# A change to a kernel

A Trainium2 kernel in raw Bass. Each change is traced through the code before it is run; then its result is given, and at the end why.

## The inputs

From the reference program:

~~~python
D_MODEL = 1024
BATCH = 1
SEQ = 256
DEPTH = 2
CHUNK = 64
Q_BLOCK = 128
ROPE_THETA = 500000.0
HEAD_DIM = 64
MLA_HEADS = 8
DIFF_HEADS = 4
FOX_HEADS = 4
D_MIX = (MLA_HEADS + DIFF_HEADS + FOX_HEADS) * HEAD_DIM
MLA_Q_RANK = 384
MLA_KV_RANK = 256
MLA_NOPE = 64
MLA_ROPE = 32
MLA_V = HEAD_DIM
DIFF_QK = HEAD_DIM // 2
DIFF_V = HEAD_DIM
DIFF_ROT = DIFF_QK // 4
DIFF_W = DIFF_HEADS * HEAD_DIM
FOX_W = FOX_HEADS * HEAD_DIM
IN_SPLITS = (MLA_Q_RANK, MLA_KV_RANK, MLA_ROPE,
             DIFF_W, DIFF_W, DIFF_W,
             FOX_W, FOX_W, FOX_W, FOX_HEADS)
IN_COLS = MLA_Q_RANK + MLA_KV_RANK + MLA_ROPE + 3 * DIFF_W + 3 * FOX_W + FOX_HEADS
N_EXPERTS = 16
N_GROUPS = 4
GROUP_SIZE = N_EXPERTS // N_GROUPS
TOP_K = 2
D_EXPERT = 512
DEEPNORM_ALPHA = (2 * DEPTH) ** 0.25
DEEPNORM_BETA = (8 * DEPTH) ** -0.25
LN_EPS = 1e-5
RMS_EPS = 1e-6
NEG_INF = -1e30
F32 = jnp.float32
DEPTH_2 = 1
QBLK = 128
EPS = 1e-6
REC_HEADS = 4
REC_DK = 128
REC_DV = 128
ATT_HEADS = 8
def setup_inputs(seed=0):
    out = dict(first_inputs(seed))
    for name, value in second_inputs(seed + 1).items():
        if name != "x":
            out[name + "_2"] = value
    return out
def setup_inputs(seed=0):
    import zlib
    import numpy as np
    out = dict(_drawn_inputs(seed))
    spreads = {}
    factors = {'mla_q_norm_g': 8.0,
     'mla_kv_norm_g': 3.451,
     'diff_lam_k1': 3.684,
     'diff_subln_g': 2.792,
     'norm1_g_2': 3.137,
     'norm2_g_2': 5.682,
     'lb_logits_2': 6.311,
     'rec_out_g_2': 8.0,
     'q_norm_g_2': 8.0,
     'k_norm_g_2': 8.0,
     'idx_k_norm_g_2': 3.944,
     'idx_k_norm_b_2': 5.08,
     'attn_out_g_2': 8.0,
     'b_rg_2': 6.687,
     'b_re_2': 8.0}
    for name, (base, spread) in spreads.items():
        noise = np.random.default_rng([zlib.crc32(name.encode()), seed]).standard_normal(out[name].shape)
        drawn = base * np.exp(spread * noise) if base else spread * noise
        out[name] = jnp.asarray(drawn.astype(out[name].dtype))
    for name, factor in factors.items():
        out[name] = (out[name] * factor).astype(out[name].dtype)
    return out
~~~

## The kernel

This version passes the check below. Parts that the changes do not touch are left out, as marked.

~~~python
from contextlib import ExitStack, contextmanager
import math
import numpy as np
import concourse.bass as bass
from concourse import mybir
F32 = mybir.dt.float32
I32 = mybir.dt.int32
U32 = mybir.dt.uint32
ALU = mybir.AluOpType
ACT = mybir.ActivationFunctionType
AX = mybir.AxisListType.X
P = 128
SEQ = 256
TILES = SEQ // P
D = 1024
DC = D // P
DEPTH = 2
HEADS = 8
CHUNK = 64
NEG = -1e30
MLA_Q, MLA_KV, MLA_ROPE, MLA_NOPE = 384, 256, 32, 64
MLA_QK = MLA_NOPE + MLA_ROPE
DIFF_QK, DIFF_ROT, DIFF_HEADS = 32, 8, 4
FOX_HEADS = 4
HD = 64
# ... lines 26 to 31 left out
BUCKETS = 32
# ... lines 33 to 37 left out
CAP = 64
SLOT = 4096
SLOTS = 6
BANKS, BANK = 8, 512
TAB = {}
# ... lines 43 to 72 left out
    pair = (s // (2 * size) == t // (2 * size)) & (s // size % 2 == 0) & (t // size % 2 == 1)
# ... lines 74 to 80 left out
SCRATCH = {"mod": (6 * D,), "bias_rows": (HEADS * P * 2 * SEQ + 2 * SEQ,)}
def bucket_table():
    rel = np.arange(-(SEQ - 1), SEQ)
# ... lines 84 to 119 left out
    def send(self, eng, pairs):
        for dst, src in pairs:
            eng.dma_start(dst, src).then_inc(self.sem, 16)
        self.sent += len(pairs)
    def arrive(self, eng):
        eng.wait_ge(self.sem, 16 * self.sent)
def build(nc, a, scratch, outs, stop=None):
    ctx = ExitStack()
    with ctx:
        def sb(name, shape, dt=F32):
            return ctx.enter_context(nc.sbuf_tensor(name, shape, dt))
# ... lines 131 to 139 left out
        small = sb("small", [P, 512])
        index = sb("index", [P, 16], U32)
        crowded = sb("crowded", [P, 1], I32)
        ps = ctx.enter_context(nc.psum_tensor("ps", [P, BANKS, BANK], F32))
# ... lines 144 to 146 left out
        ident, upto, before, ones = (table(x) for x in ("ident", "upto", "before", "ones"))
# ... lines 148 to 189 left out
        small_loads = Small(ctx.enter_context(nc.semaphore("small_loads")))
# ... lines 191 to 193 left out
        def stage(*names):
            with ExitStack() as s:
                sems = [s.enter_context(nc.semaphore(x)) for x in names]
                with nc.Block(no_gpsimd_drain=True) as block:
                    yield sems, block
                for x in sems:
                    nc.sync.sem_clear(x)
        class Chain:
            def __init__(self, eng, sem):
                self.eng, self.sem, self.n = eng, sem, 0
            def __call__(self, ins):
                ins.then_inc(self.sem, 1)
                self.n += 1
                self.eng.wait_ge(self.sem, self.n)
        V, S, G, T = nc.vector, nc.scalar, nc.gpsimd, nc.tensor
        def bc(x, dims, at):
            return x.unsqueeze(at).broadcast_to(tuple(dims))
# ... lines 211 to 233 left out
                def _(act):
                    for b in range(0, banks, 2):
                        copy(act, b, act_copied, lambda o, i: S.activation(o, i, ACT.Copy))
                @block.vector
                def _(dve):
                    for b in range(1, banks, 2):
                        copy(dve, b, dve_copied, V.tensor_copy)
        def project_stage(xT, chunks, jobs, sync=None):
            with stage("group_done", "act_copied", "dve_copied") as ((group_done, act_copied, dve_copied), block):
                copied = (act_copied, dve_copied)
# ... lines 244 to 253 left out
                def _(sp):
                    ring.feed(sp, ring.used)
                    if sync is not None:
                        sync(sp)
                @block.tensor
                def _(pe):
                    for i, (u, lo, width, _) in enumerate(jobs):
                        w = ring.view(u, chunks)
                        pe.wait_ge(ring.landed[u % SLOTS], ring.landings(u))
                        for t in range(TILES):
                            if i >= BANKS // 2:
                                pe.wait_ge(copied[t], i - BANKS // 2 + 1)
                            for c in range(chunks):
                                last = T.matmul(ps[:, (TILES * i + t) % BANKS, 0:width],
# ... lines 268 to 270 left out
                            last.then_inc(sem, by)
                def copy(eng, t, op):
                    for i, (_, _, width, dst) in enumerate(jobs):
                        sem, value, _ = signals[i, t]
                        eng.wait_ge(sem, value)
                        op(dst(t), ps[:, (TILES * i + t) % BANKS, 0:width]).then_inc(copied[t], 1)
                @block.scalar
                def _(act):
                    copy(act, 0, lambda o, i: S.activation(o, i, ACT.Copy))
                @block.vector
# ... lines 281 to 287 stand in the diff
                    link = Chain(dve, chain)
                    for t in range(TILES):
# ... lines 290 to 405 stand in the diff
            link(V.tensor_copy(pos, positions_i[:, :]))
            turns = small[:, 96:176].rearrange("p (t c f) -> p t c f", t=TILES, c=2)
            a0, n0 = TAB["freq_mla"][0], (MLA_ROPE + DIFF_ROT) // 2
# ... lines 409 to 415 left out
            for t in range(TILES):
# ... lines 417 to 422 left out
                z = ang[:, t, 0, :]
                link(V.tensor_scalar(z, x, math.pi / 2, None, ALU.add))
# ... lines 425 to 441 stand in the diff
        router_w = par[:, 4948:5076].rearrange("p (c e) -> p c e", c=DC)
        cond, cond_silu = par[:, 5076:5084], par[:, 5084:5092]
        def par_at(names, name):
            at, n = names[name]
# ... lines 446 to 455 left out
        with stage("start", "cond_done") as ((start, cond_done), block):
            @block.sync
            def _(sp):
                sp.dma_start(h[:, :, :], a["x"][0].rearrange("(t p) n -> p t n", p=P)).then_inc(start, 16)
                sp.dma_start(tab[:, :], a["tab"]).then_inc(start, 16)
                ring.feed(sp, 0)
                sp.wait_ge(start, 80)
            @block.scalar
            def _(act):
                for dst, src in norm_pairs("ln1", a["ln_in_g"], a["ln_in_b"]):
                    act.dma_start(dst, src).then_inc(start, 16)
                with nc.allow_non_contiguous_dma("256 positions"):
                    act.dma_start(positions_i[:, :], a["positions"].rearrange("o (t p) -> p (o t)", p=P))\
                        .then_inc(start, 16)
            @block.gpsimd
            def _(pool):
                with nc.allow_non_contiguous_dma("1024 elements"):
                    pool_loads.send(pool, layer_pairs(0) + [
                        (cond, a["c_2"].rearrange("o (c p) -> p (o c)", p=P)),
                        (router_w, a["router_w"].rearrange("(c p) e -> p c e", p=P))])
# ... lines 476 to 479 left out
            def _(sp):
                pool_loads.arrive(sp)
            @block.scalar
            def _(act):
                S.activation(trig[:, :, :, :], ang, ACT.Sin).then_inc(sines, 1)
# ... lines 485 to 487 left out
                def _(sp):
                    sp.dma_start(outs[0].rearrange("(t p) n -> p t n", p=P), h[:, :, :]).then_inc(store, 16)
                    sp.wait_ge(store, 16)
# ... lines 491 to 572 left out
        def experts_stage(first, tokens, pairs):
# ... lines 574 to 592 left out
            with stage(*names) as (sems, block):
# ... lines 594 to 599 left out
                def _(pool):
                    pool_loads.send(pool, pairs)
                    pool_loads.arrive(pool)
# ... lines 603 to 733 left out
                def _(dve):
# ... lines 735 to 752 left out
                    with dve.Else():
# ... lines 754 to 759 left out
                        with dve.Fori(0, PAIRS) as i:
# ... lines 761 to 765 left out
                            dve.wait_ge(turned, i + 1)
                            V.tensor_copy(selT, ps[:, 7, 0:SEQ]).then_inc(selT_done, 1)
# ... lines 768 to 771 left out
                            dve.wait_ge(unit_used, i * SLOTS + (first + 6))
# ... lines 773 to 779 left out
        def turn_h(sync=None):
            turn_stage(lambda t, c: h[:, t, c * P:(c + 1) * P], DC, P, hT, sync)
# ... lines 782 to 788 stand in the diff
            return mix
        def modulation_stage(units, part):
            n = len(units)
            assert ring.used == units[0]
            first, ring.used = units[0], ring.after(units[-1])
            row = par[0:1, 0:n * 512]
            partial = par[:, 2 * D:4 * D].rearrange("p (i n) -> p i n", i=n)
            names = ("cond_done", "copied", "summed", "added")
            with stage(*names) as ((cond_done, copied, summed, added), block):
                @block.sync
                def _(sp):
                    ring.feed(sp, ring.used)
# ... lines 801 to 807 stand in the diff
                    for i, u in enumerate(units):
                        w = ring.view(u, DC)
                        pe.wait_ge(landed[u % SLOTS], ring.landings(u))
                        for c in range(DC):
                            g = c % 4
                            last = T.matmul(ps[32 * g:32 * g + 32, i, :], cond_silu[:, c:c + 1]
                                            .broadcast_to((P, 32)), w[:, c, :], start=c < 4, stop=c >= 4)
                        last.then_inc(unit_used, ring.after(u) - u)
                    for i in range(n):
                        pe.wait_ge(copied, i + 1)
                        T.matmul(ps[0:1, 4 + i, :], table("quarters"), partial[:, i, :], start=True, stop=True)\
                            .then_inc(summed, 1)
                @block.scalar
                def _(act):
                    S.activation(cond_silu, cond, ACT.Silu).then_inc(cond_done, 1)
                    for i, u in enumerate(units):
                        act.wait_ge(unit_used, ring.after(u))
                        S.activation(partial[:, i, :], ps[:, i, :], ACT.Copy).then_inc(copied, 1)
                @block.vector
                def _(dve):
                    for i in range(n):
                        dve.wait_ge(summed, i + 1)
                        x = row[:, 512 * i:512 * (i + 1)]
                        V.tensor_tensor(x, x, ps[0:1, 4 + i, :], ALU.add).then_inc(added, 1)
        def ada_pair(part):
            return [(par[0:1, 0:2048], a["b_ada_2"][0:1, 2048 * part:2048 * (part + 1)])]
# ... lines 834 to 837 left out
        p2 = lambda name: par_at(PAR2, name)
        mod_in = region(10 * D, 2, D)
# ... lines 840 to 850 left out
        for l in range(DEPTH):
# ... lines 852 to 858 left out
            base = TILES * IN1
            kv = region(base, TILES, HEADS, 128)
            qT, kT = region(base + 2048, HEADS, SEQ), region(base + 4096, HEADS, SEQ)
            prob, probT = region(base + 6144, HEADS, SEQ), region(base + 8192, TILES * HEADS, P)
# ... lines 863 to 868 left out
            q96 = region(base + 6144, TILES, HEADS, MLA_QK)
# ... lines 870 to 874 left out
            project_stage(cT[:, 3:5, :], 2, [(ukv, o, 512, lambda t, o=o: kv_flat[:, t, o:o + 512])
# ... lines 876 to 905 stand in the diff
            turn_stage(lambda t, i: z[:, t, d0 + 32 * i:d0 + 32 * i + 32], HEADS, DIFF_QK, qT)
            turn_stage(lambda t, i: z[:, t, d0 + 256 + 32 * i:d0 + 256 + 32 * i + 32], HEADS, DIFF_QK, kT,
                       send_ada(1))
            lam = small[:, 500:501]
            with stage("chain", "asked", "answered") as ((chain, asked, answered), block):
# ... lines 911 to 913 left out
                def _(dve):
                    link = Chain(dve, chain)
                    link(V.tensor_tensor(w, lams[:, :, 0, :], lams[:, :, 1, :], ALU.mult))
                    V.tensor_reduce(small[:, 192:194], w, AX, ALU.add).then_inc(asked, 1)
                    dve.wait_ge(answered, 1)
                    link(V.tensor_tensor(small[:, 196:197], small[:, 194:195], small[:, 195:196], ALU.subtract))
                    link(V.tensor_scalar(lam, small[:, 196:197], lam_init, None, ALU.add))
                @block.scalar
# ... lines 922 to 934 stand in the diff
            if ada:
                modulation_stage(ada[4:8], 1)
            rms_stage([(out8[:, t, 8:12, :], out8[:, t, 8:12, :], 1e-6, [bc(p1("sub_g"), (P, 4, HD), 1)])
                       for t in range(TILES)], region(base, 2048))
# ... lines 939 to 944 left out
            fox = region(base, TILES, FOX_HEADS, SEQ)
# ... lines 946 to 961 left out
                def _(act):
                    act.wait_ge(asked, 1)
                    S.activation(e, n, ACT.Exp).then_inc(answered, 1)
                    act.wait_ge(answered, 1)
                    S.activation(e, e, ACT.Ln, bias=1.0).then_inc(answered, 1)
            with stage("summed", "chain") as ((summed, chain), block):
                @block.tensor
                def _(pe):
                    T.matmul(ps[:, 0, 0:4], upto, log_f[:, 0, :], start=True, stop=True)
                    T.matmul(ps[:, 1, 0:4], ones, log_f[:, 0, :], start=True, stop=False)
                    T.matmul(ps[:, 1, 0:4], upto, log_f[:, 1, :], start=False, stop=True).then_inc(summed, 1)
                    for i in range(FOX_HEADS):
                        f = [log_f[:, t, i:i + 1].broadcast_to((P, P)) for t in range(TILES)]
                        row = ps[:, 2 + i, :]
                        T.matmul(row[:, 0:P], f[0], upto, start=True, stop=True)
                        T.matmul(row[:, P:SEQ], f[0], ones, start=True, stop=False)
                        T.matmul(row[:, P:SEQ], f[1], upto, start=False, stop=True).then_inc(summed, 1)
                @block.vector
                def _(dve):
                    link = Chain(dve, chain)
                    dve.wait_ge(summed, 1)
                    link(V.tensor_copy(cum, ps[:, 0:2, 0:4]))
                    for i in range(FOX_HEADS):
                        dve.wait_ge(summed, i + 2)
                        for t in range(TILES):
                            link(V.tensor_scalar(fox[:, t, i, :], ps[:, 2 + i, 0:SEQ], -1.0, cum[:, t, i:i + 1],
                                                 ALU.mult, ALU.add))
# ... lines 989 to 996 stand in the diff
            layer_norm_stage(1e-5, p1("ln1_g"), p1("ln1_b"), mix)
# ... lines 998 to 1002 left out
            with stage("scores") as ((scores,), block):
                @block.scalar
                def _(act):
                    S.activation(small[:, 0:32].rearrange("p (t e) -> p t e", t=TILES), ps[:, 0:2, 0:16],
                                 ACT.Sigmoid).then_inc(scores, 1)
# ... lines 1008 to 1014 left out
                return
# ... lines 1016 to 1031 stand in the diff
        project_stage(hT, DC, [(u, 0, min(512, IN2 - 512 * i), lambda t, i=i: z[:, t, 512 * i:min(512 * i + 512, IN2)])
                               for i, u in enumerate(plan2["in"])],
                      lambda sp: (small_loads.send(sp, [(logits[:, i, :], every(a["lb_logits_2"][i], 512))
                                                        for i in range(2)]), small_loads.arrive(sp)))
# ... lines 1036 to 1040 left out
        with stage("chain", "asked", "answered") as ((chain, asked, answered), block):
            @block.scalar
            def _(act):
                S.activation(k_rows, z[:, :, 512:1024], ACT.Sigmoid).then_inc(answered, 1)
                act.wait_ge(asked, 1)
                S.activation(logits, logits, ACT.Exp).then_inc(answered, 1)
                S.activation(z[:, :, 0:512], z[:, :, 0:512], ACT.Silu).then_inc(answered, 1)
                act.wait_ge(asked, 3)
                S.activation(z[:, :, 512:1024], z[:, :, 512:1024], ACT.Ln).then_inc(answered, 1)
# ... lines 1050 to 1066 left out
        for i in range(REC_HEADS):
            names = ("spanned", "grown", "spread_done", "paired", "chain", "masked", "summed")
            with stage(*names) as ((spanned, grown, spread_done, paired, chain, masked, summed), block):
                qT, kT = recT[:, 0, i, :], recT[:, 1, i, :]
# ... lines 1071 to 1132 left out
            def _(act):
                S.activation(z[:, :, 1536:2048], z[:, :, 1536:2048], ACT.Silu).then_inc(gated, 1)
# ... lines 1135 to 1140 left out
        buckets, rel = p2("buckets")[0:BUCKETS], p2("rel")[0:BUCKETS]
        with stage("spread_rows", "copied_rows", "stored") as ((spread_rows, copied_rows, stored), block):
            @block.tensor
            def _(pe):
                for i in range(HEADS):
                    T.matmul(ps[:, i, :], rel[:, i:i + 1].broadcast_to((BUCKETS, P)), buckets,
                             start=True, stop=True).then_inc(spread_rows, 1)
            @block.scalar
            def _(act):
                for i in range(HEADS):
                    act.wait_ge(spread_rows, i + 1)
                    S.activation(bias_rows[:, i, :], ps[:, i, :], ACT.Copy).then_inc(copied_rows, 1)
# ... lines 1153 to 1186 left out
            def _(act):
                act.wait_ge(moment, 1)
                S.activation(small[:, 22:24], small[:, 20:22], ACT.Sqrt).then_inc(rooted, 1)
        turn_stage(lambda t, i: z[:, t, 3584 + HD * i:3584 + HD * (i + 1)], HEADS, HD, iqT)
        turn_stage(lambda t, i: z[:, t, 4096:4160], 1, HD, ikT)
        with stage("scored", "chain") as ((scored, chain), block):
            @block.tensor
            def _(pe):
                for t in range(TILES):
                    for i in range(HEADS):
                        last = T.matmul(ps[:, 4 * t + i // 2, (i % 2) * SEQ:(i % 2 + 1) * SEQ],
                                        iqT[0:HD, i, t * P:(t + 1) * P], ikT[0:HD, 0, :], start=True, stop=True)
                    last.then_inc(scored, 1)
            @block.vector
            def _(dve):
                link = Chain(dve, chain)
                weighed = region(z_n + 2048, HEADS, SEQ)
                best = small[:, 0:8]
                for t in range(TILES):
                    dve.wait_ge(scored, t + 1)
# ... lines 1207 to 1210 left out
                    link(V.tensor_tensor(work[:, t, :], work[:, t, :], masks["chunk_mask"][:, t, :], ALU.add))
# ... lines 1212 to 1215 left out
                    bias = z[:, t, 0:HEADS * SEQ].rearrange("p (h k) -> p h k", k=SEQ)
                    link(V.tensor_tensor(bias, bias, bc(work[:, t, :], (P, HEADS, SEQ), 1), ALU.add))
        qT, kT, prob = (region(z_n + 2048 * i, HEADS, SEQ) for i in range(3))
        probT = room.rearrange("p (j q) -> p j q", q=P)
# ... lines 1220 to 1227 stand in the diff
            vector_stage(lambda link: link(V.tensor_copy(h[:, :, :], mixed)))
            finish_here()
            return
        norm_g, shift, scale = (region((4 + i) * D, D) for i in range(3))
# ... lines 1232 to 1236 left out
        def add_gated(gate, rows):
            def program(link):
                for t in range(TILES):
                    link(V.tensor_tensor(rows[:, t, :], rows[:, t, :], gate, ALU.mult))
                    link(V.tensor_tensor(h[:, t, :], h[:, t, :], rows[:, t, :], ALU.add))
# ... lines 1242 to 1248 stand in the diff
            base = 288
            @block.scalar
            def _(act):
                for t in range(TILES):
                    act.wait_ge(asked, 2 * t + 1)
                    S.activation(small[:, 24:28], small[:, 20:24], ACT.Exp).then_inc(answered, 1)
                    act.wait_ge(asked, 2 * t + 2)
                    S.activation(small[:, 29:30], small[:, 28:29], ACT.Exp).then_inc(answered, 1)
# ... lines 1257 to 1292 left out
    for name, value in given.items():
        value = _np.ascontiguousarray(value)
# ... lines 1295 to 1298 left out
    scratch = {n: nc.dram_tensor(f"scratch_{n}", s, F32, kind="Internal").ap() for n, s in SCRATCH.items()}
# ... lines 1300 to 1302 left out
~~~

## The check

Each version is built for the chip and then run in the instruction-level simulator with its race detector on. The run must end, and the outputs must be finite and agree with the reference within bounds. A version can fail by a data race, a semaphore race, a deadlock, NaN or inf, wrong values, a read of memory that it has not written, or a refusal by the build. The simulator fills memory that was never written with NaN and refuses most reads of bytes that still belong to an earlier tile. The race detector takes semaphore waits and drains, with what follows from them, as order. Queue order serves between TensorE's matmuls and transposes, except in the row-tile case below; on another engine it does not order a compute instruction's write after an earlier compute instruction's read, whatever the distance. It also counts as data races, when nothing orders them, two engines on one PSUM bank and 32-partition quadrant, reads included; two matmuls from different row tiles of one tiling mode into one bank and quadrant; and two Pool instructions in which different Q7 cores both read or both write the same 16 partitions, the cores being counted from each operand's start partition. A wait on an engine's compute instruction covers its earlier compute instructions. Most reads of SBUF or PSUM bytes last written under another tensor's name are refused, padding included.

## Change 1, to the kernel above

~~~diff
--- before.py
+++ after.py
@@ -281,7 +281,8 @@
                 def _(dve):
                     copy(dve, 1, V.tensor_copy)
         def layer_norm_stage(eps, gain, bias, mix=None):
-            with stage("chain", "rooted", "moment") as ((chain, rooted, moment), block):
+            names = ("chain", "rooted", "moment", "offset", "normed", "scaled")
+            with stage(*names) as ((chain, rooted, moment, offset, normed, scaled), block):
                 stats, mv = small[:, 0:24].rearrange("p (t s) -> p t s", t=TILES), small[:, 24:28]
                 @block.vector
                 def _(dve):
@@ -290,116 +291,175 @@
                         if mix is not None:
                             link(V.scalar_tensor_tensor(h[:, t, :], h[:, t, :], ALPHA, mix[:, t, :],
                                                         ALU.mult, ALU.add))
-                        for j in range(2):
-                            link(V.bn_stats(stats[:, t, 6 * j:6 * j + 6], h[:, t, 512 * j:512 * j + 512]))
+                        V.bn_stats(stats[:, t, 0:6], h[:, t, 0:512])
+                        link(V.bn_stats(stats[:, t, 6:12], h[:, t, 512:1024]))
                         link(V.bn_aggr(mv[:, 2 * t:2 * t + 2], stats[:, t, :]))
-                    V.tensor_scalar(small[:, 28:30], mv[:, 1:4:2], eps, None, ALU.add).then_inc(moment, 1)
-                    dve.wait_ge(rooted, 1)
-                    link(V.reciprocal(small[:, 32:34], small[:, 30:32]))
-                    for t in range(TILES):
-                        link(V.tensor_scalar(h[:, t, :], h[:, t, :], mv[:, 2 * t:2 * t + 1],
-                                             small[:, 32 + t:33 + t], ALU.subtract, ALU.mult))
-                        link(V.tensor_tensor(h[:, t, :], h[:, t, :], gain, ALU.mult))
-                        link(V.tensor_tensor(h[:, t, :], h[:, t, :], bias, ALU.add))
+                        V.tensor_scalar(small[:, 28 + t:29 + t], mv[:, 2 * t + 1:2 * t + 2], eps, None, ALU.add)\
+                            .then_inc(moment, 1)
+                    for t in range(TILES):
+                        dve.wait_ge(rooted, t + 1)
+                        link(V.reciprocal(small[:, 32 + t:33 + t], small[:, 30 + t:31 + t]))
+                        V.scalar_tensor_tensor(small[:, 34 + t:35 + t], mv[:, 2 * t:2 * t + 1], -1.0,
+                                               small[:, 32 + t:33 + t], ALU.mult, ALU.mult).then_inc(offset, 1)
+                    dve.wait_ge(normed, 1)
+                    link(V.tensor_tensor(h[:, 0, :], h[:, 0, :], gain, ALU.mult))
+                    link(V.tensor_tensor(h[:, 0, :], h[:, 0, :], bias, ALU.add))
                 @block.scalar
                 def _(act):
-                    act.wait_ge(moment, 1)
-                    S.activation(small[:, 30:32], small[:, 28:30], ACT.Sqrt).then_inc(rooted, 1)
+                    for t in range(TILES):
+                        act.wait_ge(moment, t + 1)
+                        S.activation(small[:, 30 + t:31 + t], small[:, 28 + t:29 + t], ACT.Sqrt).then_inc(rooted, 1)
+                    for t in range(TILES):
+                        act.wait_ge(offset, t + 1)
+                        S.activation(h[:, t, :], h[:, t, :], ACT.Identity, bias=small[:, 34 + t:35 + t],
+                                     scale=small[:, 32 + t:33 + t]).then_inc(normed, 1)
+                @block.gpsimd
+                def _(pool):
+                    pool.wait_ge(normed, 2)
+                    G.tensor_tensor(h[:, 1, :], h[:, 1, :], gain, ALU.mult).then_inc(scaled, 1)
+                    pool.wait_ge(scaled, 1)
+                    G.tensor_tensor(h[:, 1, :], h[:, 1, :], bias, ALU.add).then_inc(scaled, 1)
         def rms_stage(jobs, squares):
             with stage("chain", "rooted", "moment") as ((chain, rooted, moment), block):
+                at, places = 0, []
+                for x, *_ in jobs:
+                    places.append(slice(at, at + x.shape[1]))
+                    at += x.shape[1]
+                total = at
+                assert total <= 80
+                sums, means, roots, scales = (small[:, 80 * i:80 * i + total] for i in range(4))
                 @block.vector
                 def _(dve):
                     link = Chain(dve, chain)
-                    for i, (x, out, eps, factors) in enumerate(jobs):
-                        g, w = x.shape[1], x.shape[2]
-                        sq = squares[:, 0:g * w].rearrange("p (g w) -> p g w", g=g)
+                    for (x, out, eps, factors), g in zip(jobs, places):
+                        n, w = x.shape[1], x.shape[2]
+                        sq = squares[:, 0:n * w].rearrange("p (g w) -> p g w", g=n)
                         link(V.tensor_tensor(sq, x, x, ALU.mult))
-                        link(V.tensor_reduce(small[:, 0:g], sq, AX, ALU.add))
-                        V.tensor_scalar(small[:, 32:32 + g], small[:, 0:g], 1.0 / w, eps, ALU.mult, ALU.add)\
+                        link(V.tensor_reduce(sums[:, g], sq, AX, ALU.add))
+                        V.tensor_scalar(means[:, g], sums[:, g], 1.0 / w, eps, ALU.mult, ALU.add)\
                             .then_inc(moment, 1)
-                        dve.wait_ge(rooted, i + 1)
-                        link(V.reciprocal(small[:, 96:96 + g], small[:, 64:64 + g]))
-                        link(V.tensor_tensor(out, x, bc(small[:, 96:96 + g], (P, g, w), 2), ALU.mult))
+                    dve.wait_ge(rooted, 1)
+                    link(V.reciprocal(scales, roots))
+                    for (x, out, eps, factors), g in zip(jobs, places):
+                        n, w = x.shape[1], x.shape[2]
+                        if n == 1:
+                            link(V.scalar_tensor_tensor(out[:, 0], x[:, 0], scales[:, g], factors[0][:, 0],
+                                                        ALU.mult, ALU.mult))
+                            continue
+                        link(V.tensor_tensor(out, x, bc(scales[:, g], (P, n, w), 2), ALU.mult))
                         for f in factors:
                             link(V.tensor_tensor(out, out, f, ALU.mult))
                 @block.scalar
                 def _(act):
-                    for i, (x, *_) in enumerate(jobs):
-                        g = x.shape[1]
-                        act.wait_ge(moment, i + 1)
-                        S.activation(small[:, 64:64 + g], small[:, 32:32 + g], ACT.Sqrt).then_inc(rooted, 1)
+                    act.wait_ge(moment, len(jobs))
+                    S.activation(roots, means, ACT.Sqrt).then_inc(rooted, 1)
         def attend_stage(heads, dh, qT, kT, value, scale, bias, out, prob, probT, combine=None, sync=None):
-            mx, total = small[:, 0:heads], small[:, 8:8 + heads]
+            items = [(t, g) for t in range(TILES) for g in range(heads // 4)]
+            last_item = len(items)
+            weights = [prob[:, 4 * i:4 * i + 4, :] for i in range(2)]
+            weightsT = [probT[:, 8 * i:8 * i + 8, :] for i in range(2)]
+            less_max = [small[:, 4 * i:4 * i + 4] for i in range(2)]
+            total = [small[:, 8 + 4 * i:12 + 4 * i] for i in range(2)]
             names = ("scored", "chain", "ready", "weighed", "turned", "copied", "mixed_v", "written")
             with stage(*names) as ((scored, chain, ready, weighed, turned, copied, mixed_v, written), block):
                 if sync is not None:
                     block.sync(sync)
-                def scores(t):
-                    return ps[:, 4 * t:4 * t + heads // 2, :].rearrange("p b (j k) -> p (b j) k", j=2)
-                def turned_p(t):
-                    return ps[:, 4 * t:4 * t + (t + 1) * heads // 4, :].rearrange(
-                        "p b (h q) -> p (b h) q", q=P)
-                def result(t):
-                    return ps[:, 2 + t, 0:heads * HD].rearrange("p (h d) -> p h d", h=heads)
+                def scores(k):
+                    return ps[:, 2 * (k % 2):2 * (k % 2) + 2, :].rearrange("p b (j k) -> p (b j) k", j=2)
+                turned_p = ps[:, 4:6, :].rearrange("p b (h q) -> p (b h) q", q=P)
+                def result(k):
+                    return ps[:, 6 + k % 2, 0:4 * HD].rearrange("p (h d) -> p h d", h=4)
                 @block.tensor
                 def _(pe):
-                    for t in range(TILES):
+                    def score(k):
+                        t, g = items[k]
                         keys = (t + 1) * P
-                        for i in range(heads):
-                            last = T.matmul(scores(t)[:, i, 0:keys], qT[0:dh, i, t * P:(t + 1) * P],
-                                            kT[0:dh, i, 0:keys], start=True, stop=True)
+                        if k >= 2:
+                            pe.wait_ge(ready, k - 1)
+                        for i in range(4):
+                            last = T.matmul(scores(k)[:, i, 0:keys], qT[0:dh, 4 * g + i, t * P:(t + 1) * P],
+                                            kT[0:dh, 4 * g + i, 0:keys], start=True, stop=True)
                         last.then_inc(scored, 1)
-                    for t in range(TILES):
-                        pe.wait_ge(weighed, t + 1)
+                    score(0)
+                    score(1)
+                    for k, (t, g) in enumerate(items):
+                        pe.wait_ge(weighed, 4 * k + 4)
+                        if k:
+                            pe.wait_ge(copied, k)
                         for j in range(t + 1):
-                            for i in range(heads):
-                                last = T.transpose(turned_p(t)[:, j * heads + i, :],
-                                                   prob[:, i, j * P:(j + 1) * P], ident)
+                            for i in range(4):
+                                last = T.transpose(turned_p[:, 4 * j + i, :],
+                                                   weights[k % 2][:, i, j * P:(j + 1) * P], ident)
                         last.then_inc(turned, 1)
-                        pe.wait_ge(copied, t + 1)
-                        for i in range(heads):
+                        if k + 2 < last_item:
+                            score(k + 2)
+                        pe.wait_ge(copied, k + 1)
+                        if k >= 2:
+                            pe.wait_ge(written, k - 1)
+                        for i in range(4):
                             for j in range(t + 1):
-                                last = T.matmul(result(t)[:, i, :], probT[:, j * heads + i, :], value(j, i),
-                                                start=j == 0, stop=j == t)
+                                last = T.matmul(result(k)[:, i, :], weightsT[k % 2][:, 4 * j + i, :],
+                                                value(j, 4 * g + i), start=j == 0, stop=j == t)
                         last.then_inc(mixed_v, 1)
                 @block.scalar
                 def _(act):
-                    for t in range(TILES):
+                    def weigh(k):
+                        t, _ = items[k]
+                        act.wait_ge(ready, k + 1)
+                        if k >= 2:
+                            act.wait_ge(written, k - 1)
+                        for i in range(4):
+                            x = weights[k % 2][:, i, 0:(t + 1) * P]
+                            S.activation(x, x, ACT.Exp, bias=less_max[k % 2][:, i:i + 1],
+                                         accum_out=total[k % 2][:, i:i + 1]).then_inc(weighed, 1)
+                    weigh(0)
+                    for k, (t, _) in enumerate(items):
+                        if k + 1 < last_item:
+                            weigh(k + 1)
+                        act.wait_ge(turned, k + 1)
+                        if k >= 2:
+                            act.wait_ge(mixed_v, k - 1)
+                        n = 4 * (t + 1)
+                        S.activation(weightsT[k % 2][:, 0:n, :], turned_p[:, 0:n, :], ACT.Copy).then_inc(copied, 1)
+                @block.vector
+                def _(dve):
+                    link = Chain(dve, chain)
+                    def prepare(k):
+                        t, g = items[k]
                         keys = (t + 1) * P
-                        act.wait_ge(ready, t + 1)
-                        S.activation(prob[:, 0:heads, 0:keys], prob[:, 0:heads, 0:keys], ACT.Exp)\
-                            .then_inc(weighed, 1)
-                        act.wait_ge(turned, t + 1)
-                        if t:
-                            act.wait_ge(mixed_v, t)
-                        n = (t + 1) * heads
-                        S.activation(probT[:, 0:n, :], turned_p(t), ACT.Copy).then_inc(copied, 1)
-                @block.vector
-                def _(dve):
-                    link = Chain(dve, chain)
-                    for t in range(TILES):
-                        keys = (t + 1) * P
-                        s = prob[:, 0:heads, 0:keys]
-                        dve.wait_ge(scored, t + 1)
-                        if t:
-                            dve.wait_ge(turned, t)
-                        link(V.scalar_tensor_tensor(s, scores(t)[:, :, 0:keys], scale, bias(t, keys),
+                        s = weights[k % 2][:, :, 0:keys]
+                        dve.wait_ge(scored, k + 1)
+                        if k >= 2:
+                            dve.wait_ge(turned, k - 1)
+                        link(V.scalar_tensor_tensor(s, scores(k)[:, :, 0:keys], scale, bias(t, g, keys),
                                                     ALU.mult, ALU.add))
-                        link(V.tensor_reduce(mx, s, AX, ALU.max))
-                        V.tensor_tensor(s, s, bc(mx, (P, heads, keys), 2), ALU.subtract).then_inc(ready, 1)
-                        dve.wait_ge(weighed, t + 1)
-                        link(V.tensor_reduce(total, s, AX, ALU.add))
-                        link(V.reciprocal(total, total))
-                        dve.wait_ge(mixed_v, t + 1)
+                        V.tensor_reduce(less_max[k % 2], s, AX, ALU.max, negate=True).then_inc(ready, 1)
+                    prepare(0)
+                    prepare(1)
+                    for k, (t, g) in enumerate(items):
+                        if k + 2 < last_item:
+                            prepare(k + 2)
+                        dve.wait_ge(weighed, 4 * k + 4)
+                        link(V.reciprocal(total[k % 2], total[k % 2]))
+                        dve.wait_ge(mixed_v, k + 1)
                         if combine is None:
-                            link(V.tensor_tensor(out(t), result(t), bc(total, (P, heads, HD), 2), ALU.mult))
+                            last = V.tensor_tensor(out(t, g), result(k), bc(total[k % 2], (P, 4, HD), 2), ALU.mult)
                         else:
-                            combine(link, t, result(t), total)
+                            last = combine(link, t, g, result(k), total[k % 2])
+                        last.then_inc(written, 1)
         def vector_stage(program):
             with stage("chain") as ((chain,), block):
                 @block.vector
                 def _(dve):
                     program(Chain(dve, chain))
+        def two_tiles_stage(program):
+            with stage("dve_chain", "pool_chain") as ((dve_chain, pool_chain), block):
+                @block.vector
+                def _(dve):
+                    program(V, Chain(dve, dve_chain), 0)
+                @block.gpsimd
+                def _(pool):
+                    program(G, Chain(pool, pool_chain), 1)
         ang = small[:, 16:96].rearrange("p (t c f) -> p t c f", t=TILES, c=2)
         def trig_program(link):
             pos = small[:, 0:TILES]
@@ -425,17 +485,17 @@
                 link(V.tensor_scalar(y, z, math.pi, -two_pi, ALU.is_gt, ALU.mult))
                 link(V.tensor_tensor(z, z, y, ALU.add))
                 link(V.tensor_scalar(ang[:, t, :, :], ang[:, t, :, :], 3.1415925, -3.1415925, ALU.min, ALU.max))
-        def rope(link, x, heads, width, t, first, n, tmp):
+        def rope(on, link, x, heads, t, first, n, tmp):
             cos = bc(trig[:, t, 0, first:first + n], (P, heads, n), 1)
             sin = bc(trig[:, t, 1, first:first + n], (P, heads, n), 1)
             x1, x2 = x[:, :, 0:n], x[:, :, n:2 * n]
             y = tmp[:, 0:4 * heads * n].rearrange("p (i h n) -> p i h n", i=4, h=heads)
-            link(V.tensor_tensor(y[:, 0], x1, cos, ALU.mult))
-            link(V.tensor_tensor(y[:, 1], x2, sin, ALU.mult))
-            link(V.tensor_tensor(y[:, 2], x2, cos, ALU.mult))
-            link(V.tensor_tensor(y[:, 3], x1, sin, ALU.mult))
-            link(V.tensor_tensor(x1, y[:, 0], y[:, 1], ALU.subtract))
-            link(V.tensor_tensor(x2, y[:, 2], y[:, 3], ALU.add))
+            on.tensor_tensor(y[:, 0], x1, cos, ALU.mult)
+            on.tensor_tensor(y[:, 1], x2, sin, ALU.mult)
+            on.tensor_tensor(y[:, 2], x2, cos, ALU.mult)
+            link(on.tensor_tensor(y[:, 3], x1, sin, ALU.mult))
+            on.tensor_tensor(x1, y[:, 0], y[:, 1], ALU.subtract)
+            link(on.tensor_tensor(x2, y[:, 2], y[:, 3], ALU.add))
         PAR1 = {"ln1_g": (0, D), "ln1_b": (D, D), "ln2_g": (2 * D, D), "ln2_b": (3 * D, D), "q_g": (4096, 384),
                 "kv_g": (4480, 256), "sub_g": (4736, 64), "fox_b": (4800, 4), "lam": (4804, 128),
                 "router_b": (4932, 16)}
@@ -782,7 +842,7 @@
         def output_stage(units, pairs):
             oT = region(TILES * D, DC, SEQ)
             turn_stage(lambda t, c: mixed[:, t, c * P:(c + 1) * P], DC, P, oT,
-                       lambda sp: small_loads.send(sp, pairs))
+                       lambda sp: (small_loads.arrive(sp), small_loads.send(sp, pairs)))
             mix = region(0, TILES, D)
             project_stage(oT, DC, [(u, 0, 512, lambda t, i=i: mix[:, t, i * 512:(i + 1) * 512])
                                    for i, u in enumerate(units)], small_loads.arrive)
@@ -801,7 +861,6 @@
                     sp.wait_ge(added, n)
                     small_loads.send(sp, [(scratch["mod"][part * n * 512:(part + 1) * n * 512]
                                            .rearrange("(o n) -> o n", o=1), row)])
-                    small_loads.arrive(sp)
                 @block.tensor
                 def _(pe):
                     pe.wait_ge(cond_done, 1)
@@ -876,30 +935,28 @@
                                              for o in (0, 512)])
             k96 = region(base + 8192, TILES, HEADS, MLA_QK)
             tmp = region(base + 2048, 2048)
-            def rope_program(link):
+            def rope_program(on, link, t):
                 r0 = MLA_Q + MLA_KV
-                for t in range(TILES):
-                    rope(link, q96[:, t, :, MLA_NOPE:], HEADS, MLA_QK, t, 0, MLA_ROPE // 2, tmp)
-                    rope(link, z[:, t, r0:r0 + MLA_ROPE].unsqueeze(1), 1, MLA_ROPE, t, 0, MLA_ROPE // 2, tmp)
-                    link(V.tensor_copy(k96[:, t, :, 0:MLA_NOPE], kv[:, t, :, 0:MLA_NOPE]))
-                    link(V.tensor_copy(k96[:, t, :, MLA_NOPE:],
-                                       bc(z[:, t, r0:r0 + MLA_ROPE], (P, HEADS, MLA_ROPE), 1)))
-                    d0 = r0 + MLA_ROPE
-                    for o in (d0, d0 + 256):
-                        rope(link, z[:, t, o:o + 256].rearrange("p (h d) -> p h d", h=8), 8, DIFF_QK, t,
-                             MLA_ROPE // 2, DIFF_ROT // 2, tmp)
-            vector_stage(rope_program)
+                mine = tmp[:, 1024 * t:1024 * (t + 1)]
+                rope(on, link, q96[:, t, :, MLA_NOPE:], HEADS, t, 0, MLA_ROPE // 2, mine[:, 0:512])
+                rope(on, link, z[:, t, r0:r0 + MLA_ROPE].unsqueeze(1), 1, t, 0, MLA_ROPE // 2, mine[:, 512:576])
+                on.tensor_copy(k96[:, t, :, 0:MLA_NOPE], kv[:, t, :, 0:MLA_NOPE])
+                on.tensor_copy(k96[:, t, :, MLA_NOPE:], bc(z[:, t, r0:r0 + MLA_ROPE], (P, HEADS, MLA_ROPE), 1))
+                d0 = r0 + MLA_ROPE
+                rope(on, link, z[:, t, d0:d0 + 512].rearrange("p (h d) -> p h d", h=16), 16, t, MLA_ROPE // 2,
+                     DIFF_ROT // 2, mine[:, 576:832])
+            two_tiles_stage(rope_program)
             turn_stage(lambda t, i: q96[:, t, i, :], HEADS, MLA_QK, qT)
             ada = plan[l]["ada"]
             def send_ada(part):
-                return (lambda sp: small_loads.send(sp, ada_pair(part))) if ada else None
+                return (lambda sp: (small_loads.arrive(sp), small_loads.send(sp, ada_pair(part)))) if ada else None
             turn_stage(lambda t, i: k96[:, t, i, :], HEADS, MLA_QK, kT, send_ada(0))
             out8 = mixed.rearrange("p t (h d) -> p t h d", d=HD)
             masks = {n: table(n).rearrange("p (t k) -> p t k", t=TILES) for n in ("chunk_mask", "causal_mask")}
-            def chunk_bias(t, keys):
-                return bc(masks["chunk_mask"][:, t, 0:keys], (P, HEADS, keys), 1)
+            def chunk_bias(t, g, keys):
+                return bc(masks["chunk_mask"][:, t, 0:keys], (P, 4, keys), 1)
             attend_stage(HEADS, MLA_QK, qT, kT, lambda j, i: kv[:, j, i, MLA_NOPE:], MLA_QK ** -0.5, chunk_bias,
-                         lambda t: out8[:, t, 0:8, :], prob, probT, sync=small_loads.arrive)
+                         lambda t, g: out8[:, t, 4 * g:4 * g + 4, :], prob, probT, sync=small_loads.arrive)
             if ada:
                 modulation_stage(ada[0:4], 0)
             d0 = MLA_Q + MLA_KV + MLA_ROPE
@@ -922,13 +979,13 @@
                 def _(act):
                     act.wait_ge(asked, 1)
                     S.activation(small[:, 194:196], small[:, 192:194], ACT.Exp).then_inc(answered, 1)
-            def diff_combine(link, t, res, total):
-                both = region(base, HEADS, HD)
-                link(V.tensor_tensor(both, res, bc(total, (P, HEADS, HD), 2), ALU.mult))
+            def diff_combine(link, t, g, res, total):
+                both = region(base, 4, HD)
+                link(V.tensor_tensor(both, res, bc(total, (P, 4, HD), 2), ALU.mult))
                 pair = both.rearrange("p (h j) d -> p h j d", j=2)
-                odd = region(base + 512, DIFF_HEADS, HD)
+                odd = region(base + 512, 2, HD)
                 link(V.tensor_scalar(odd, pair[:, :, 1, :], lam, None, ALU.mult))
-                link(V.tensor_tensor(out8[:, t, 8:12, :], pair[:, :, 0, :], odd, ALU.subtract))
+                return V.tensor_tensor(out8[:, t, 8 + 2 * g:10 + 2 * g, :], pair[:, :, 0, :], odd, ALU.subtract)
             attend_stage(HEADS, DIFF_QK, qT, kT,
                          lambda j, i: z[:, j, d0 + 512 + (i // 2) * HD:d0 + 512 + (i // 2 + 1) * HD],
                          DIFF_QK ** -0.5, chunk_bias, None, prob, probT, diff_combine, small_loads.arrive)
@@ -989,8 +1046,8 @@
                             link(V.tensor_tensor(fox[:, t, i, :], fox[:, t, i, :], masks["causal_mask"][:, t, :],
                                                  ALU.add))
             attend_stage(FOX_HEADS, HD, qT, kT, lambda j, i: z[:, j, f0 + 512 + HD * i:f0 + 512 + HD * (i + 1)],
-                         HD ** -0.5, lambda t, keys: fox[:, t, :, 0:keys],
-                         lambda t: out8[:, t, 12:16, :], prob, probT, sync=small_loads.arrive)
+                         HD ** -0.5, lambda t, g, keys: fox[:, t, :, 0:keys],
+                         lambda t, g: out8[:, t, 12:16, :], prob, probT, sync=small_loads.arrive)
             if ada:
                 modulation_stage(ada[8:12], 2)
             mix = output_stage(plan[l]["out"], norm_pairs("ln1", a["ln1_g"][l], a["ln1_b"][l]))
@@ -1016,16 +1073,51 @@
         plan2 = plan[DEPTH]
         room = p2("room")
         z_n = TILES * IN2
-        def modulated_stage(gain, scale, shift, out, squares):
-            rms_stage([(h[:, t, :].unsqueeze(1), out[:, t, :].unsqueeze(1), 1e-6, [gain.unsqueeze(1)])
-                       for t in range(TILES)], squares)
-            def modulate(link):
-                for t in range(TILES):
-                    link(V.scalar_tensor_tensor(squares[:, 0:D], scale, 1.0, out[:, t, :], ALU.add, ALU.mult))
-                    link(V.tensor_tensor(out[:, t, :], squares[:, 0:D], shift, ALU.add))
-            vector_stage(modulate)
+        def modulated_stage(gain, scale, shift, out, squares, sync=None):
+            names = ("chain", "summed", "moment", "rooted", "pool_chain")
+            with stage(*names) as ((chain, summed, moment, rooted, pool_chain), block):
+                sums, means, roots, scales = (small[:, 2 * i:2 * i + 2] for i in range(4))
+                if sync is not None:
+                    sync(block)
+                @block.scalar
+                def _(act):
+                    for t in range(TILES):
+                        S.activation(squares[:, t, :], h[:, t, :], ACT.Square, accum_out=sums[:, t:t + 1])\
+                            .then_inc(summed, 1)
+                    act.wait_ge(moment, 1)
+                    S.activation(roots, means, ACT.Sqrt).then_inc(rooted, 1)
+                @block.vector
+                def _(dve):
+                    link = Chain(dve, chain)
+                    link(V.scalar_tensor_tensor(scale, scale, 1.0, gain, ALU.add, ALU.mult))
+                    dve.wait_ge(summed, TILES)
+                    V.tensor_scalar(means, sums, 1.0 / D, 1e-6, ALU.mult, ALU.add).then_inc(moment, 1)
+                    dve.wait_ge(rooted, 1)
+                    link(V.reciprocal(scales, roots))
+                    for t in range(TILES):
+                        link(V.scalar_tensor_tensor(out[:, t, :], h[:, t, :], scales[:, t:t + 1], scale,
+                                                    ALU.mult, ALU.mult))
+                    link(V.tensor_tensor(out[:, 0, :], out[:, 0, :], shift, ALU.add))
+                @block.gpsimd
+                def _(pool):
+                    pool.wait_ge(chain, 4)
+                    G.tensor_tensor(out[:, 1, :], out[:, 1, :], shift, ALU.add).then_inc(pool_chain, 1)
+        def biases(block):
+            buckets, rel = p2("buckets")[0:BUCKETS], p2("rel")[0:BUCKETS]
+            row = p2("room")[0:HEADS, 0:2 * SEQ]
+            @block.tensor
+            def _(pe):
+                T.matmul(ps[0:HEADS, 0, :], rel, buckets, start=True, stop=True).then_inc(bias_done, 1)
+            @block.sync
+            def _(sp):
+                sp.wait_ge(bias_done, 2)
+                small_loads.send(sp, [(scratch["bias"], row)])
+                small_loads.arrive(sp)
+            @block.gpsimd
+            def _(pool):
+                pass
         u_rows = region(6 * D, TILES, D)
-        modulated_stage(p2("norm_g"), mod_in[:, 1], mod_in[:, 0], u_rows, region(8 * D, TILES * D))
+        modulated_stage(p2("norm_g"), mod_in[:, 1], mod_in[:, 0], u_rows, region(8 * D, TILES, D))
         turn_stage(lambda t, c: u_rows[:, t, c * P:(c + 1) * P], DC, P, hT)
         z = region(0, TILES, IN2)
         logits = region(z_n + 4096, 2, 512)
@@ -1220,8 +1312,9 @@
         turn_stage(lambda t, i: z[:, t, 2048 + HD * i:2048 + HD * (i + 1)], HEADS, HD, qT)
         turn_stage(lambda t, i: z[:, t, 2560 + HD * i:2560 + HD * (i + 1)], HEADS, HD, kT)
         attend_stage(HEADS, HD, qT, kT, lambda j, i: z[:, j, 3072 + HD * i:3072 + HD * (i + 1)], HD ** -0.5,
-                     lambda t, keys: z[:, t, 0:HEADS * SEQ].rearrange("p (h k) -> p h k", k=SEQ)[:, :, 0:keys],
-                     lambda t: out8[:, t, 8:16, :], prob, probT)
+                     lambda t, g, keys: z[:, t, 0:HEADS * SEQ].rearrange("p (h k) -> p h k", k=SEQ)
+                     [:, 4 * g:4 * g + 4, 0:keys],
+                     lambda t, g: out8[:, t, 8 + 4 * g:12 + 4 * g, :], prob, probT)
         rms_stage([(out8[:, t, 8:16, :], out8[:, t, 8:16, :], 1e-6,
                     [p2("att_g").rearrange("p (h d) -> p h d", d=HD)]) for t in range(TILES)], region(z_n, 2048))
         if stop in ("mixed2",):
@@ -1242,7 +1335,7 @@
             vector_stage(program)
         moe_rows = region(8 * D, TILES, D)
         add_gated(p2("gate"), mix)
-        modulated_stage(norm_g, scale, shift, moe_rows, region(12 * D, TILES * D))
+        modulated_stage(norm_g, scale, shift, moe_rows, region(12 * D, TILES, D))
         turn_stage(lambda t, c: moe_rows[:, t, c * P:(c + 1) * P], DC, P, hT)
         router_stage(rw, 20)
         with stage("chain", "asked", "answered") as ((chain, asked, answered), block):
~~~

### Trace

1. The hunks, in order.
 - `layer_norm_stage`: per-tile moments; normalization on ACT; tile 1's affine on Pool; small[0:36], h; sems offset, normed, scaled.
 - `rms_stage`: all jobs batched; small[0:320]; one Sqrt; a fused path for n == 1.
 - `attend_stage`: items (t, g) of four heads; scores in banks 0-3, transposes 4-5, results 6-7; prob, probT, small[0:16] double buffered.
 - `two_tiles_stage` and `rope`: tile 0 on DVE, tile 1 on Pool.
 - `output_stage`, `send_ada`: `arrive` before `send`; `modulation_stage` loses its `arrive`.
 - `rope_program`, bias and output lambdas, `diff_combine`: new signatures.
 - `modulated_stage`: Square with accumulation, fused scale, Pool adds shift to tile 1; `biases` is new.

2. Layer norm, DVE side. The first `bn_stats` has no link; the second has one, and a wait on a later instruction covers the earlier one, so `bn_aggr` reads all 12 stats. For t=0, `moment` becomes 1 after small[28] is written from mv[1]; t=1 uses small[29] and mv[3]. ACT waits 1 then 2 and writes small[30], small[31]. Reciprocals go to small[32], [33], linked; offsets -mean*rstd to [34], [35]. Are all bytes written before ACT reads them as scale and bias? `act.wait_ge(offset, t + 1)` follows both writes. Identity then gives rstd*h - mean*rstd, the old formula.

3. Layer norm, ownership of h. ACT writes h[0] (normed 1), then h[1] (normed 2). DVE takes h[0] after normed 1, while ACT may be on h[1]: disjoint bytes. Pool waits normed 2, and its second op waits `scaled` 1. SBUF operands only, legal for Pool. Its last op brings `scaled` to 2, and nothing in the stage waits for 2. Is that write ordered before the next stage reads h[1]? The stage ends through `nc.Block(no_gpsimd_drain=True)`, then `sem_clear`. If the block's end leaves Pool's pipeline undrained, the next reader of h[1] races. The printed Pool programs of the old code end in `pool_loads.arrive(pool)`, so they do not settle it. What the flag omits is builder behaviour; the Trainium skill does not say. This stays open.

4. RMS. For 2 jobs of n=4, places are 0:4 and 4:8, total 8; sums at small[0:8], means [80:88], roots [160:168], scales [240:248]. The shared `squares` is rewritten by job 1 only after job 0's linked reduce. ACT waits `moment` = len(jobs), so every mean exists; DVE waits `rooted` 1. `lam` at small[500:501] is beyond 320. In the n == 1 path, `out[:, 0]`, `x[:, 0]` and `factors[0][:, 0]` are [P, w], with scales[:, g] as [P, 1]. The left-out jobs' factor lists are not seen.

5. Attention with 8 heads: items (0,0), (0,1), (1,0), (1,1). DVE: prepare(0) and (1) need scored 1, 2 and give ready 1, 2. ACT: weigh(0), weigh(1) give weighed 4, 8. PE k=0: weighed 4, transposes, turned 1; score(2) waits ready 1, scored 3; waits copied 1, which ACT gives after weigh(1). DVE's prepare(2) needs scored 3 and turned 1: available. Then mixed_v 1, written 1. ACT's weigh(2) needs ready 3 and written 1. PE k=1: weighed 8, copied 1, turned 2, score(3) on ready 2. DVE's prepare(3) needs scored 4, turned 2. ACT's weigh(3) needs ready 4, written 2; DVE gives written 2 after mixed_v 2. PE k=2 needs weighed 12, from weigh(2), then copied 3 and written 1. k=3 needs weighed 16 and written 2. No cycle. With four heads there are two items and no refill.

6. Attention, buffer reuse. score(2) rewrites banks 0-1 after ready 1, so prepare(0)'s linked PSUM read is done. prepare(2) rewrites weights[0] after turned 1, which follows weighed 4, so less_max[0] has been consumed too. weigh(2) writes total[0] after written 1. Banks 4-5: PE waits copied k, ACT waits turned k+1. weightsT[0] is rewritten after mixed_v 1; bank 6 after written 1. Rows per half: four of prob, eight of probT, filling the old 8 and 16. Each result head finishes its j chain before the next head's start, so clearing has-written bits loses no partial sum.

7. `diff_combine` returns an unlinked last op that reads `both` and `odd`. Does the next combine overwrite `both` too soon? Between them stands `link(V.reciprocal(total[k % 2], total[k % 2]))`, whose wait covers the earlier read. For g=1 the output is heads 10:12, pairs of two: shapes agree.

8. ScalarE's accumulator, by the Trainium skill's activation-table page, adds results along the free dim. Four Exp instructions each have their own column of total and their own `weighed` increment, so each sum covers one head. `negate=True` supplies -max as bias.

9. Rope. Scratch per tile: 4*8*16=512 at 0, 64 at 512, 4*16*4=256 at 576; end 832 of 1024. The fourth product's link covers the first three before y is read; the second rope's final link precedes the k96 copy of z. Pool consecutive instructions do not synchronize its cores, but these have semaphore waits, and all operands start at partition 0. The last rope's link also covers the k96 copies, so Pool itself waits before this stage ends.

10. Small loads. The removed `arrive` let the row's DMA to scratch finish inside the stage. Can `send_ada(1)` overwrite par[0:1, 0:2048] while that DMA reads? Its lambda calls `small_loads.arrive(sp)` first, at the full count. `output_stage` does likewise after part 2. The sender of part 2 is left out.

11. `modulated_stage`: links number scale 1, reciprocals 2, out[0] 3, out[1] 4, shift on out[0] 5. Pool's `chain` 4 therefore covers out[1]. squares take 8D:10D, u_rows 6D:8D, mod_in from 10D; later 12D:14D against 8D:10D. (1+scale)*gain is formed before use: same algebra. Pool's final increment of `pool_chain` has no waiter, the open point of step 3 again.

12. `biases` names `bias_done` and scratch["bias"], neither printed, but no changed line calls it: both `modulated_stage` calls omit sync. A nested function's free names are not looked up until it runs.

13. Weighing: no fault is established. The riskiest access is Pool's last write of h[1] or out[1], with only the block's end between it and the next stage's reader; if that leaves Pool unordered, a data race comes first. The deep attention pipeline is closed by `act.wait_ge(written, k - 1)` and its partners. The forecast is a pass, with real doubt on the Pool tail.

Verdict before the run: it passes the check (chance of passing: 62 in 100).

### Result

The version failed with a semaphore race.

~~~text
SemaphoreRace: SP (I-164) clears semaphore 116:scaled from 2 to 0 but is not ordered after these increments of it, which may then land after it:
  Pool (I-141) (incremented it to 2)
~~~

## Trying a fix

Step 3 found the gap: nothing waits for `scaled` at 2. I-141 is Pool's bias add; SP's I-164 clears semaphore 116 without order after it. Step 11's `pool_chain` has the same slip. Each Pool program must wait for its own last increment before the block ends.

~~~diff
--- before.py
+++ after.py
@@ -320,4 +320,5 @@
                     pool.wait_ge(scaled, 1)
                     G.tensor_tensor(h[:, 1, :], h[:, 1, :], bias, ALU.add).then_inc(scaled, 1)
+                    pool.wait_ge(scaled, 2)
         def rms_stage(jobs, squares):
             with stage("chain", "rooted", "moment") as ((chain, rooted, moment), block):
@@ -1103,4 +1104,5 @@
                     pool.wait_ge(chain, 4)
                     G.tensor_tensor(out[:, 1, :], out[:, 1, :], shift, ALU.add).then_inc(pool_chain, 1)
+                    pool.wait_ge(pool_chain, 1)
         def biases(block):
             buckets, rel = p2("buckets")[0:BUCKETS], p2("rel")[0:BUCKETS]
~~~

Pool reaches the block's end only after its last add has completed, so both clears and the next readers of tile 1 follow that add. The counts 2 and 1 are what each program itself produces, so neither wait can deadlock. The remaining doubt is a later fault that the first report hid, perhaps in the small loads after the removed `arrive` or in left-out lines. A pass is the likelier outcome. Chance of passing: 77 in 100.

The patched version passed the check.

The run confirms that with the two waits the reported race is gone and that the check finds no other fault; the patched version was not run on a chip. The try said that each Pool program must wait for its own last increment. That is one way; a wait for that count by another engine, placed before the clear, would also order the clear. The patch cures the fault: Pool's tile 1 work stays, and only Pool's reaching the block's end before its last add is complete is given up. No run tested the `pool_chain` wait alone, so it rests on the code.

## Why change 1 failed

The deciding rule comes from the message together with `no_gpsimd_drain=True`: a clear must be ordered after every earlier increment of its semaphore. The Trainium skill's GPSIMD page adds that completion gates what waits on the instruction's semaphore. Before the change these adds ran on DVE through `link`, which waits after each instruction, and neither stage had a Pool program.

A chip is exposed too: a late increment would leave a cleared semaphore at 1, and a later stage could read `h[:, 1, :]` before the add lands. No run shows how often.

The trace in hindsight. Step 3 reached the place and quoted `nc.Block(no_gpsimd_drain=True)` and `sem_clear`, but asked only whether the next reader of `h[1]` races. The clear itself was never tested as an access to `scaled`. The step then left the point open as builder behaviour, although the flag's name says that Pool is not drained.

The printed code held a second clue: `pool_loads.arrive(pool)` and the Pool `Chain` both end in a wait, as step 9 observed for the rope. A Pool program that raised a semaphore of its own stage and ended without one stood out. Step 3 overstated that the printed Pool programs of the old code end in `pool_loads.arrive(pool)`: the one in the stage `start` ends, as printed, in `pool_loads.send(pool, ...)`, and a later `pool_loads.arrive(sp)` does the waiting on SP.

Step 11 found the same gap in `pool_chain`, which the patched version closes as well. Step 13 was wrong to forecast a pass over this gap, and it named a data race as the possible failure where the clear of the semaphore is reported first.

To carry over. When a change adds Pool work to a block that ends with `no_gpsimd_drain=True` and then clears its semaphores, check that a wait or an explicit drain orders Pool's last increment before the clear. Pool's own wait at the end of its program does, and so does a wait by another engine that the clear follows. Test the clear as well as the next reader of the data.
